# A change to a kernel

A Trainium2 kernel in Tile. Each change is traced through the code before it is run; then its result is given, and at the end why.

## The inputs

From the reference program:

~~~python
D_MODEL = 1024
BATCH = 1
SEQ = 2048
DEPTH = 1
CHUNK = 64
D_MIX = 2 * D_MODEL
SSD_WIDTH = D_MIX // 2
SSD_HEAD_DIM = 64
SSD_HEADS = SSD_WIDTH // SSD_HEAD_DIM
SSD_GROUPS = 2
SSD_STATE = 128
SSD_CONV = 4
SSD_XBC = SSD_WIDTH + 2 * SSD_GROUPS * SSD_STATE
ML_WIDTH = D_MIX - SSD_WIDTH
ML_HEADS = 8
ML_HEAD_DIM = ML_WIDTH // ML_HEADS
ML_CONV = 4
IN_COLS = (SSD_WIDTH + SSD_XBC + SSD_HEADS) + (4 * ML_WIDTH + 2 * ML_HEADS)
MOE_GROUPS = 4
EXPERTS_PER_GROUP = 8
N_EXPERTS = MOE_GROUPS * EXPERTS_PER_GROUP
TOP_K = 2
D_EXPERT = D_MODEL // 2
EPS = 1e-6
STAB_INIT = -1e30
kernel_name = "hybrid_ssd_mlstm_hiermoe_block"
_drawn_inputs = setup_inputs
def setup_inputs(seed: int = 0) -> dict:
    key = jax.random.key(seed)
    ks = jax.random.split(key, 26)
    nrm = lambda k, s, sc: jax.random.normal(k, s, jnp.float32) * sc
    dt0 = jnp.exp(jax.random.uniform(ks[6], (DEPTH, SSD_HEADS), jnp.float32, math.log(1e-3), math.log(1e-1)))
    return {
        "x": jax.random.normal(ks[0], (BATCH, SEQ, D_MODEL), jnp.float32),
        "norm1_w": 1.0 + nrm(ks[1], (DEPTH, D_MODEL), 0.02),
        "w_in": nrm(ks[2], (DEPTH, D_MODEL, IN_COLS), D_MODEL ** -0.5),
        "ssd_conv_w": nrm(ks[3], (DEPTH, SSD_CONV, SSD_XBC), SSD_CONV ** -0.5),
        "ssd_conv_b": nrm(ks[4], (DEPTH, SSD_XBC), 0.02),
        "ssd_dt_bias": dt0 + jnp.log(-jnp.expm1(-dt0)),
        "ssd_a_log": jnp.log(jax.random.uniform(ks[5], (DEPTH, SSD_HEADS), jnp.float32, 1.0, 16.0)),
        "ssd_d": 1.0 + nrm(ks[7], (DEPTH, SSD_HEADS), 0.1),
        "ssd_norm_w": 1.0 + nrm(ks[8], (DEPTH, SSD_WIDTH), 0.02),
        "ml_conv_w": nrm(ks[9], (DEPTH, ML_CONV, 2 * ML_WIDTH), ML_CONV ** -0.5),
        "ml_conv_b": nrm(ks[10], (DEPTH, 2 * ML_WIDTH), 0.02),
        "ml_i_bias": nrm(ks[11], (DEPTH, ML_HEADS), 0.1),
        "ml_f_bias": 3.0 + 3.0 * jax.random.uniform(ks[12], (DEPTH, ML_HEADS), jnp.float32),
        "ml_norm_w": 1.0 + nrm(ks[13], (DEPTH, ML_WIDTH), 0.02),
        "w_out": nrm(ks[14], (DEPTH, D_MIX, D_MODEL), D_MIX ** -0.5),
        "norm2_w": 1.0 + nrm(ks[15], (DEPTH, D_MODEL), 0.02),
        "router_g_w": nrm(ks[16], (DEPTH, D_MODEL, MOE_GROUPS), D_MODEL ** -0.5),
        "router_g_b": nrm(ks[17], (DEPTH, MOE_GROUPS), 0.01),
        "router_e_w": nrm(ks[18], (DEPTH, D_MODEL, N_EXPERTS), D_MODEL ** -0.5),
        "router_e_b": nrm(ks[19], (DEPTH, N_EXPERTS), 0.01),
        "exp_w_gate": nrm(ks[20], (DEPTH, N_EXPERTS, D_MODEL, D_EXPERT), D_MODEL ** -0.5),
        "exp_w_up": nrm(ks[21], (DEPTH, N_EXPERTS, D_MODEL, D_EXPERT), D_MODEL ** -0.5),
        "exp_w_down": nrm(ks[22], (DEPTH, N_EXPERTS, D_EXPERT, D_MODEL), D_EXPERT ** -0.5),
        "norm_f_w": 1.0 + nrm(ks[23], (D_MODEL,), 0.02),
    }
def setup_inputs(seed=0):
    import zlib
    import numpy as np
    out = dict(_drawn_inputs(seed))
    spreads = {}
    factors = {'ssd_norm_w': 10.332,
     'ml_conv_b': 4.011,
     'ml_i_bias': 64.0,
     'ml_norm_w': 16.059,
     'router_g_b': 28.155,
     'router_e_b': 19.045,
     'norm_f_w': 8.469,
     'norm2_w': 4.923}
    for name, (base, spread) in spreads.items():
        noise = np.random.default_rng([zlib.crc32(name.encode()), seed]).standard_normal(out[name].shape)
        drawn = base * np.exp(spread * noise) if base else spread * noise
        out[name] = __import__('jax').numpy.asarray(drawn.astype(out[name].dtype))
    for name, factor in factors.items():
        out[name] = (out[name] * factor).astype(out[name].dtype)
    return out
~~~

## The kernel

This version passes the check below. Parts that the changes do not touch are left out, as marked.

~~~python
from contextlib import ExitStack
from itertools import chain, islice
import concourse.bass as bass
import concourse.tile as tile
from concourse import mybir
from concourse._compat import with_exitstack
F32 = mybir.dt.float32
F32R = mybir.dt.float32r
I32 = mybir.dt.int32
U32 = mybir.dt.uint32
AF = mybir.ActivationFunctionType
OP = mybir.AluOpType
PSUM = bass.MemoryType.PSUM
DRAM = bass.MemoryType.DRAM
D = 1024
S = 2048
T = 512
NB = S // T
L = 128
NC = T // L
KD = D // 128
SH = 16
MH = 8
NE = 32
ASIDE = (4, 5, 6, 7, 24, 25, 26, 27)
NG = 4
NL = NE + NG
GE = NE // NG
FE = 512
EPS = 1e-6
NEG = -1e30
Z0, X0, B0, DT0, Q0, K0, V0, O0, I0 = 0, 1024, 2048, 2560, 2576, 3600, 4624, 5648, 6672
KSCALE = 128 ** -0.5
# ... lines 34 to 39 stand in the diff
    return ap.to_broadcast(shape)
@with_exitstack
def hybrid_block_kernel(ctx, tc, x, norm1_w, w_in, ssd_conv_w, ssd_conv_b, ssd_dt_bias, ssd_a_log,
                        ssd_d, ssd_norm_w, ml_conv_w, ml_conv_b, ml_i_bias, ml_f_bias, ml_norm_w,
                        w_out, norm2_w, router_g_w, router_g_b, router_e_w, router_e_b,
                        exp_w_gate, exp_w_up, exp_w_down, norm_f_w, out, nblk=NB, dbg=None):
    nc = tc.nc
    V, A, G, PE = nc.vector, nc.scalar, nc.gpsimd, nc.tensor
    dbg = dbg or {}
    consts = ctx.enter_context(tc.tile_pool(name="consts", bufs=1))
    dram = ctx.enter_context(tc.tile_pool(name="dram", bufs=1, space=DRAM))
    x1d = dram.tile([S, D], F32, name="x1d")
    accd = dram.tile([S, D], F32, name="accd")
    rx, mx = ExitStack(), ExitStack()
    rt = rx.enter_context(tc.tile_pool(name="rt", bufs=1, side="right"))
    ps_s = ctx.enter_context(tc.tile_pool(name="ps_s", bufs=2, space=PSUM))
    ps_y = ctx.enter_context(tc.tile_pool(name="ps_y", bufs=2, space=PSUM))
    pers = mx.enter_context(tc.tile_pool(name="pers", bufs=1))
    hp = mx.enter_context(tc.tile_pool(name="hp", bufs=2))
    ring = mx.enter_context(tc.tile_pool(name="ring", bufs=6))
    blk = mx.enter_context(tc.tile_pool(name="blk", bufs=1))
    gcol = mx.enter_context(tc.tile_pool(name="gcol", bufs=2))
    wp = mx.enter_context(tc.tile_pool(name="wp", bufs=2))
    tmp = mx.enter_context(tc.tile_pool(name="tmp", bufs=2))
    ps_acc = mx.enter_context(tc.tile_pool(name="ps_acc", bufs=4, space=PSUM))
    def sc(shape, name):
        return ps_s.tile(shape, F32, name=name, tag="sc")
    def x_load(b):
        xt = []
        for i in range(4):
            if i % 2 == 0:
                xi = ring.tile([128, 2, D], F32, name="xi", tag="ring")
            nc.sync.dma_start(xi[:, i % 2, :], x[b * T + i * 128:b * T + i * 128 + 128, :])
            xt.append(xi[:, i % 2, :])
        return xt
    x0 = x_load(0)
    it = tmp.tile([128, 128], I32, name="it", tag="ta")
    G.iota(it, pattern=[[1, 128]], base=0, channel_multiplier=-1)
    ident = consts.tile([128, 128], F32, name="ident")
    V.tensor_scalar(ident, it, 0.0, None, op0=OP.is_equal)
    tri = pers.tile([128, 128], F32, name="tri")
    V.tensor_scalar(tri, it, 0.0, None, op0=OP.is_ge)
    neg = pers.tile([128, 128], F32, name="neg")
    V.tensor_scalar(neg, tri, 1.0, -NEG, op0=OP.subtract, op1=OP.mult)
    ones = consts.tile([128, 128], F32, name="ones")
    V.memset(ones, 1.0)
    selA = pers.tile([128, 24], F32R, name="selA")
    V.tensor_tensor(selA[:, 0:16], ident[:, 0:16], ident[:, 32:48], op=OP.add)
    V.tensor_tensor(selA[:, 16:24], ident[:, 64:72], ident[:, 96:104], op=OP.add)
    selB = pers.tile([64, 8], F32R, name="selB")
    V.tensor_tensor(selB, ident[0:64, 0:8], ident[0:64, 32:40], op=OP.add)
    tris = consts.tile([128, 128], F32, name="tris")
    V.tensor_scalar(tris, it, 0.0, None, op0=OP.is_gt)
    eio = consts.tile([128, NE], F32, name="eio")
    G.iota(eio, pattern=[[1, NE]], base=0, channel_multiplier=0, allow_small_or_imprecise_dtypes=True)
    gio = consts.tile([128, NE], F32, name="gio")
    G.iota(gio, pattern=[[1, NG], [0, NE // NG]], base=0, channel_multiplier=0,
           allow_small_or_imprecise_dtypes=True)
    tio = consts.tile([128, S // 128], F32, name="tio")
    G.iota(tio, pattern=[[128, S // 128]], base=0, channel_multiplier=1, allow_small_or_imprecise_dtypes=True)
# ... lines 100 to 106 stand in the diff
    dco = pers.tile([128, SH], F32, name="dco")
    wg = pers.tile([128, KD, 64], F32R, name="wg")
    selg = pers.tile([64, 32], F32, name="selg")
    V.tensor_tensor(selg, ident[0:64, 0:32], ident[0:64, 32:64], op=OP.add)
    wr = consts.tile([128, KD, 36], F32, name="wr")
    rb = consts.tile([128, 36], F32, name="rb")
    CW_S, CW_M, CB_S, CB_M, N1, NS, NM, N2 = 0, 48, 112, 124, 140, 148, 156, 164
    if True:
        rows = tmp.tile([128, 2, 128], F32, name="rows", tag="th", bufs=3)
        V.memset(rows, 0.0)
        def prow(at, src, n):
            r, j = at % 124, at // 124
            G.dma_start(rows[r:r + n, j, :], src)
        prow(CW_S, ssd_conv_w.rearrange("k (t p) -> (k t) p", p=128), 48)
        prow(CW_M, ml_conv_w.rearrange("k (t p) -> (k t) p", p=128), 64)
        prow(CB_S, ssd_conv_b.rearrange("o (t p) -> (o t) p", p=128), 12)
        prow(CB_M, ml_conv_b.rearrange("o (t p) -> (o t) p", p=128), 16)
        prow(N1, norm1_w.rearrange("o (t p) -> (o t) p", p=128), 8)
        prow(NS, ssd_norm_w.rearrange("o (t p) -> (o t) p", p=128), 8)
        prow(NM, ml_norm_w.rearrange("o (t p) -> (o t) p", p=128), 8)
        prow(N2, norm2_w.rearrange("o (t p) -> (o t) p", p=128), 8)
        for j, w in ((0, 124), (1, 48)):
            pp = sc([128, 128], "pp")
            PE.transpose(pp[:, :w], rows[:w, j, :], ident[:w, :w])
            V.tensor_copy(pcol[:, j * 124:j * 124 + w], pp[:, :w])
        V.tensor_scalar(pcol[:, 0:N1], pcol[:, 0:N1], 0.5, None, op0=OP.mult)
        V.tensor_scalar(pcol[:, NM:NM + 8], pcol[:, NM:NM + 8], 0.5, None, op0=OP.mult)
        def brow(dst, src):
            nc.sync.dma_start(dst, src.to_broadcast([128, src.shape[1]]))
# ... lines 136 to 158 left out
    def rsqrt_steps(pool, o, v, n, pool_engine=False):
        s = pool.tile([128, n], I32, name="rs_i", tag="rs_i", bufs=2)
        V.tensor_scalar(s, v.bitcast(I32), -0.5, float(0x5F3759DF), op0=OP.mult, op1=OP.add)
        yield
        r = s.bitcast(F32)
        t = pool.tile([128, n], F32, name="rs_t", tag="rs_t", bufs=2)
        for i in range(3):
            if pool_engine:
                G.tensor_tensor(t, r, r, op=OP.mult)
                G.tensor_tensor(t, t, v, op=OP.mult)
                G.tensor_scalar(t, t, -0.5, 1.5, op0=OP.mult, op1=OP.add)
                G.tensor_tensor(o, t, r, op=OP.mult)
                r = o
                continue
            V.tensor_tensor(t, r, r, op=OP.mult)
            yield
            V.scalar_tensor_tensor(t, t, -0.5, v, op0=OP.mult, op1=OP.mult)
            yield
            V.scalar_tensor_tensor(o, t, 1.5, r, op0=OP.add, op1=OP.mult)
            yield
            r = o
    def rsqrt(pool, o, v, n):
        for _ in rsqrt_steps(pool, o, v, n):
            pass
    hist = pers.tile([128, 28, 3], F32, name="hist")
    G.memset(hist, 0.0)
    st = pers.tile([128, 2, T], F32, name="st")
    G.memset(st, 0.0)
    cst = pers.tile([128, MH, 129], F32, name="cst")
    G.memset(cst, 0.0)
# ... lines 189 to 196 left out
    def split(hi, lo, src, w=None):
        if w is None:
# ... lines 199 to 204 left out
    def wpieces(w, r0, nk, c0, scale=None):
        for kp in range(nk // 2):
            raw = wp.tile([128, 2, T], F32, name="raw", tag="raw")
            a = r0 + kp * 256
            loads.append(nc.sync.dma_start(raw, w[a:a + 256, c0:c0 + T].rearrange("(k p) c -> p k c", p=128)))
            for k in range(2):
                hi = wp.tile([128, T], F32R, name="whi", tag="whi", bufs=WB)
                lo = wp.tile([128, T], F32R, name="wlo", tag="wlo", bufs=WB)
                sw = None if scale is None else pcol[:, scale + 2 * kp + k:scale + 2 * kp + k + 1]
                split(hi, lo, raw[:, k, :], sw)
                yield 2 * kp + k, hi, lo
    def accs():
        return [ps_acc.tile([128, T], F32, name="acc", tag="acc") for _ in range(4)]
    def product(kind, w, r0, nk, c0, src, scale=None, side=iter(())):
        acc = accs()
        ps = wpieces(w, r0, nk, c0, scale)
        for k0 in range(0, nk, 2):
            two = [next(ps), next(ps)]
            for i in range(4):
# ... lines 224 to 233 left out
                with tc.issue_after(mm.ins):
                    next(side, None)
        return acc
    def conv(ps, ct, dest):
# ... lines 238 to 240 left out
        G.tensor_copy(raw[:, 0:3], hist[:, ct, :])
        A.copy(raw[:, 3:], ps)
        h = G.tensor_copy(hist[:, ct, :], raw[:, T:T + 3])
# ... lines 244 to 250 left out
        if aside:
            A.activation(t, raw[:, 0:T], AF.Identity, scale=w[0])
            G.tensor_tensor(a, a, t, op=OP.add)
# ... lines 254 to 256 left out
        V.scalar_tensor_tensor(dest, t, 1.0, a, op0=OP.add, op1=OP.mult)
    def spaced(steps, first, every=1):
        for _ in range(first):
            yield
        for _ in steps:
            for _ in range(every):
                yield
    def whole(steps):
        for _ in steps:
            pass
    def h_prep(xt, hs):
# ... lines 268 to 277 left out
        V.tensor_scalar(sst, sst, 1.0 / D, EPS, op0=OP.mult, op1=OP.add)
        rsqrt(gcol, rst, sst, 4)
        for i in range(4):
# ... lines 281 to 284 left out
            for q in range(2):
# ... lines 286 to 291 left out
                yield
    def gates1(hs, to):
        gp = ps_y.tile([64, T], F32, name="gp", tag="py")
        for k in range(KD):
            for n in range(2):
                PE.matmul(gp, wg[:, k, :], hs[k][n], start=k + n == 0, stop=k + n == KD)
            if k % 2:
                yield
        gs = tmp.tile([64, T], F32, name="gs", tag="cacc")
        A.copy(gs, gp)
        gt = sc([128, NC, 32], "gt")
        for c in range(NC):
            PE.matmul(gt[:, c, :], gs[:, c * L:c * L + L], selg, start=True, stop=True)
        yield
        gg = gcol.tile([128, NC, 32], F32, name="gg")
        V.tensor_tensor(gg, gt, bc(gb[:, None, :], [128, NC, 32]), op=OP.add)
# ... lines 308 to 314 left out
        V.tensor_scalar(sd, sy, 2.0, None, op0=OP.add)
        V.reciprocal(sd, sd)
        V.tensor_tensor(sy, sy, sd, op=OP.mult)
        V.tensor_tensor(sd, sy, sy, op=OP.mult)
        sq = rt.tile([128, NC, 24], F32, name="sq")
        V.tensor_scalar(sq, sd, 1.0 / 17, None, op0=OP.mult)
        for d in (15, 13, 11, 9, 7, 5, 3):
            V.scalar_tensor_tensor(sq, sq, 1.0 / d, sd, op0=OP.add, op1=OP.mult)
        V.scalar_tensor_tensor(sq, sq, 1.0, sy, op0=OP.add, op1=OP.mult)
        V.tensor_scalar(sa, sa, 0.0, None, op0=OP.max)
        dt = gcol.tile([128, NC, 24], F32, name="dt")
        V.scalar_tensor_tensor(dt, sq, 2.0, sa, op0=OP.mult, op1=OP.add)
# ... lines 327 to 329 left out
    def gates2(gg, dt, ad, to):
# ... lines 331 to 334 left out
        yield
# ... lines 336 to 352 left out
        def split_rows(dst, at, n, src):
            A.copy(dst[at:at + n], src)
            V.tensor_tensor(dst[at + 32:at + 32 + n], src, dst[at:at + n].bitcast(F32), op=OP.subtract)
        split_rows(br1, 0, 16, to_rows(cum[:, :, 0:16], 16, "ra"))
        yield
        lf = tmp.tile([8, T], F32, name="lf", tag="cacc")
        A.copy(lf, to_rows(ad[:, :, 16:24], 8, "rl"))
# ... lines 360 to 363 left out
        yield
# ... lines 365 to 372 left out
        yield
# ... lines 374 to 380 left out
    def route_half(n, x1, r, alloc):
# ... lines 382 to 386 left out
        for i in range(5):
# ... lines 388 to 395 left out
            if prev is not None:
# ... lines 397 to 399 left out
            yield
# ... lines 401 to 404 left out
    def route(b, r):
        sq = rt.tile([128, 4], F32, name="rsq")
# ... lines 407 to 409 left out
        V.tensor_tensor(sq, r["s2"][:, :, 0], r["s2"][:, :, 1], op=OP.add)
        V.tensor_scalar(sq, sq, 1.0 / D, EPS, op0=OP.mult, op1=OP.add)
        rsqrt(rt, r2, sq, 4)
# ... lines 413 to 425 left out
        V.tensor_reduce(pg, ge, axis=mybir.AxisListType.X, op=OP.add)
        V.reciprocal(pg, pg)
        em = rt.tile([128, 4, NE], F32, name="em", tag="em")
        V.tensor_tensor(em, bc(gio[:, None, :], [128, 4, NE]), bc(gi[:, :, None], [128, 4, NE]), op=OP.is_equal)
# ... lines 430 to 436 left out
        V.tensor_scalar(ei[:, :, 2], gi, float(NE), None, op0=OP.add)
        gt = rt.tile([128, 4, 2], F32, name="gates")
# ... lines 439 to 442 left out
        V.tensor_scalar(sm, ex, 1.0, None, op0=OP.add)
        V.reciprocal(sm, sm)
        V.tensor_tensor(gt[:, :, 0], sm, pg, op=OP.mult)
        V.tensor_tensor(gt[:, :, 1], gt[:, :, 0], ex, op=OP.mult)
        oh = rt.tile([128, 2, 4, NE], F32, name="oh")
        for n in range(2):
            V.tensor_tensor(oh[:, n], bc(eio[:, None, :], [128, 4, NE]), bc(ei[:, :, n:n + 1], [128, 4, NE]),
                            op=OP.is_equal)
        ob = rt.tile([128, 4, NL], F32, name="ob", tag="em")
        V.tensor_tensor(ob[:, :, 0:NE], oh[:, 0], oh[:, 1], op=OP.add)
        V.tensor_tensor(ob[:, :, NE:], bc(eio[:, None, 0:NG], [128, 4, NG]), bc(gi[:, :, None], [128, 4, NG]),
                        op=OP.is_equal)
        pre = rt.tile([128, 5, NL], F32, name="pre")
        V.tensor_copy(pre[:, 0, :], ohs)
        for i in range(4):
            V.tensor_tensor(pre[:, i + 1, :], pre[:, i, :], ob[:, i, :], op=OP.add)
        pr = sc([128, 4, NL], "pr")
        PE.matmul(pr.rearrange("p i e -> p (i e)"), ones, pre[:, 0:4, :].rearrange("p i e -> p (i e)"),
                  start=True, stop=False)
        PE.matmul(pr.rearrange("p i e -> p (i e)"), tris, ob.rearrange("p i e -> p (i e)"), start=False, stop=True)
        V.tensor_copy(ohs, pre[:, 4, :])
        rk = rt.tile([128, 4, 3], F32, name="rk")
        for n in range(2):
            V.tensor_tensor(oh[:, n], oh[:, n], pr[:, :, 0:NE], op=OP.mult)
            V.tensor_reduce(rk[:, :, n], oh[:, n], axis=mybir.AxisListType.X, op=OP.add)
        V.tensor_tensor(ge, ob[:, :, NE:], pr[:, :, NE:], op=OP.mult)
        V.tensor_reduce(rk[:, :, 2], ge, axis=mybir.AxisListType.X, op=OP.add)
        sl = rt.tile([128, 4, 3], I32, name="sl")
        V.scalar_tensor_tensor(sl, ei, float(S), rk, op0=OP.mult, op1=OP.add)
        tk = tio[:, 4 * b:4 * b + 4]
        en = rt.tile([128, 4, 3, 8], I32, name="ent")
        G.memset(en, 0)
        ef = en.bitcast(F32)
        V.tensor_copy(en[:, :, :, 0], bc(tk[:, :, None], [128, 4, 3]))
        last = V.tensor_tensor(ef[:, :, 0:2, 4], gt, bc(r2[:, :, None], [128, 4, 2]), op=OP.mult)
        V.tensor_copy(ef[:, :, 0:2, 3], bc(r2[:, :, None], [128, 4, 2]))
        if b == nblk - 1:
            pc = sc([1, NL], "pcnt")
# ... lines 481 to 489 stand in the diff
                                 in_=en[:, i, n, :], in_offset=None)
        for o in scat[1:]:
            tc.declare_no_dep(d.ins, o.ins, reason="other entries")
        after(d, scat[:1])
        scat.append(d)
    def stores(o, t0, x1):
        for i in range(4):
            with tc.issue_after(loads[-1].ins):
                nc.sync.dma_start(o[t0 + i * 128:t0 + i * 128 + 128, :], x1[:, i, :])
            yield
    def scaled(x1, alloc):
        for n in range(2):
            n2 = alloc([128, T], F32, name="n2", tag="cacc")
            nc.sync.dma_start(n2, norm2_w[:, n * T:n * T + T].to_broadcast([128, T]))
            for i in range(4):
                xh = x1[:, i, n * T:n * T + T]
                G.tensor_tensor(xh, xh, n2, op=OP.mult)
                yield
    def routed(b, x1, rs):
        yield from route_half(1, x1, rs, tmp.tile)
        _, en, sl = route(b, rs)
        todo.extend((en, sl, i, n) for i in range(4) for n in range(3))
    def after(d, ds):
        for o in ds:
            tc.add_manual_dep(d.ins, o.ins.name, mybir.DependencyInfo(
                mybir.DependencyClass.Sync, mybir.DependencyReason.DATA), reason="the lists")
    scat, todo = [], []
    def moe(x1, rs):
        me = ExitStack()
        wr_ = me.enter_context(tc.tile_pool(name="m_raw", bufs=RAW, reuse_waits="tile"))
        wk = me.enter_context(tc.tile_pool(name="m_w", bufs=WK, reuse_waits="tile"))
        pa = me.enter_context(tc.tile_pool(name="m_pa", bufs=4, space=PSUM, reuse_waits="tile"))
        seq = list(range(NE))
        def piece(raw):
            hi = wk.tile([128, 2, T], F32R, name="hi", tag="hi")
            lo = wk.tile([128, 2, T], F32R, name="lo", tag="lo")
            A.copy(hi, raw)
            V.tensor_tensor(lo, raw, hi.bitcast(F32), op=OP.subtract)
            return [(hi[:, k, :], lo[:, k, :]) for k in range(2)]
        def load(w, e, r, c):
            raw = wr_.tile([128, 2, T], F32, name="mraw", tag="mraw")
            w = w[e] if isinstance(e, int) else w[bass.ds(e, 1)].rearrange("o r c -> (o r) c")
            loads.append(nc.sync.dma_start(raw, w[r:r + 256, c:c + T].rearrange("(k p) c -> p k c", p=128)))
            return raw
        def up_pieces(e):
            for kp in range(KD // 2):
                for w in (exp_w_gate, exp_w_up):
                    yield piece(load(w, e, kp * 256, 0))
        def down_pieces(e):
            for n in range(2):
                for fp in range(2):
                    yield piece(load(exp_w_down, e, fp * 256, n * T))
# ... lines 542 to 547 stand in the diff
        ahead, rest = [], stream()
        def feed(n):
            ahead.extend(islice(rest, max(n, 0)))
        def pull(n):
            feed(n - len(ahead))
            w = ahead[:n]
            del ahead[:n]
            return w
        with tc.tile_pool(name="m_r", bufs=2, side="right", reuse_waits="tile") as mr:
            whole(route_half(1, x1, rs, mr.tile))
            whole(scaled(x1, mr.tile))
            whole(stores(x1d, S - T, x1))
            last, en, sl = route(nblk - 1, rs)
            for n in range(3):
                for i in range(4):
                    enlist(en, sl, i, n)
        with tc.issue_after(last[0].ins), tc.issue_after(last[1].ins):
            feed(FIRST)
        rx.close()
        mp = me.enter_context(tc.tile_pool(name="m_x", bufs=2, reuse_waits="tile"))
        nf = mp.tile([128, D], F32, name="nf", bufs=1)
        nc.sync.dma_start(nf, norm_f_w.to_broadcast([128, D]))
        xgs = [mp.tile([128, D], F32, name="xg%d" % t, bufs=1) for t in range(2)]
        pvs = [mp.tile([128, D], F32, name="pv%d" % t, bufs=1) for t in range(2)]
        fs = [mp.tile([128, D], F32, name="f%d" % t, bufs=1) for t in range(2)]
        pas = [[pa.tile([128, T], F32, name="%s%d" % (n, t), bufs=1) for n in ("pg", "pu")] for t in range(2)]
        pys = [ps_y.tile([128, T], F32, name="pyd%d" % t, tag="py") for t in range(2)]
        for t in xgs:
            V.memset(t, 0.0)
        def gather(dst, src, en):
            return G.indirect_dma_start(out=dst, out_offset=None, in_=src,
                                        in_offset=bass.IndirectOffsetOnAxis(ap=en[:, 0:1], axis=0),
                                        bounds_check=S - 1, oob_is_err=False)
        def pair(n, name):
            return [mp.tile([128, n, 128], F32R, name=name + p) for p in "hl"]
        def turn(dst, src):
            hi, lo = dst
            for q in range(hi.shape[1] // 4):
# ... lines 586 to 589 left out
        def entry(at):
            en = mp.tile([128, 8], I32, name="en", bufs=10)
            after(nc.sync.dma_start(en, lst[at, :]), scat)
            return en
        def passes(p, x, k, w, first, last):
            for n, (a, ww) in enumerate(((x[0], w[0]), (x[1], w[0]), (x[0], w[1]))):
                PE.matmul(p, a[:, k, :], ww, start=first and n == 0, stop=last and n == 2)
        def up(t, x, w, k0):
            for i, ww in enumerate(w):
                k = k0 + i // 2
                passes(pas[t][i % 2], x, k, ww, k == 0, k == KD - 1)
        def both(p, x, k, w, first, last):
            one = [(p, x[0][:, k, :], w[0]), (p[0:64], x[0][:, k, 0:64], w[1])]
            for n, (o, a, ww) in enumerate(one[::-1] if last else one):
                PE.matmul(o, a, ww, start=first and n == 0, stop=last and n == 1)
        def up_half(x, w, k0):
            for i, ww in enumerate(w):
                k = k0 + i // 2
                both(pas[1][i % 2], x, k, ww, k == 0, k == KD - 1)
        def act_half(h, en):
            rs, gr = en.bitcast(F32)[0:64, 3:4], en.bitcast(F32)[0:64, 4:5]
            u = mp.tile([64, T], F32, name="u", bufs=1)
            pg, pu = pas[1]
            A.copy(h[0:64], pg[64:128])
            A.activation(u, pu[64:128], AF.Copy, scale=gr)
            V.tensor_tensor(h[0:64], pg[0:64], h[0:64], op=OP.add)
            V.scalar_tensor_tensor(u, pu[0:64], gr, u, op0=OP.mult, op1=OP.add)
            A.activation(h[0:64], h[0:64], AF.Silu, scale=rs)
            G.tensor_tensor(h[0:64], u, h[0:64], op=OP.mult)
        def turn_half(dst, src, n):
            p = sc([128, n, 64], "mt")
# ... lines 621 to 651 stand in the diff
                                        compute_op=OP.add)
        puts, ends = [], []
        def apart(d, ds):
            for o in ds:
                tc.declare_no_dep(d.ins, o.ins, reason="rows of other tokens")
        def puti(i, t):
            d = add(t, ens[i][t])
            apart(d, [o for j, o in puts if j == i or j // GE != i // GE])
            apart(d, [o for j, o in ends if j != i // GE])
            puts.append((i, d))
        def pull_up():
            u = pull(4)
            return [p[k] for i in range(0, 4, 2) for k in range(2) for p in u[i:i + 2]]
        def pull_down():
            return [p for u in pull(2) for p in u]
        def more(n):
            feed(min(n, WK - len(ahead)))
        order = ExitStack()
        order.enter_context(tc.manual_schedule())
        ens, ns, xs, hs, ht = {}, {}, {}, {}, {}
        def entries(i):
            ens[i] = [entry(slice(seq[i] * S + t * 128, seq[i] * S + t * 128 + 128)) for t in range(2)]
            ns[i] = nc.values_load(cnt[0:1, seq[i]:seq[i] + 1], engines=ENGS, min_val=0, max_val=S // 64)
        def fetch(i):
            d = gather(xgs[0], x1d, ens[i][0])
            with tc.If(ns[i] > 2):
                gather(xgs[1], x1d, ens[i][1])
# ... lines 679 to 684 left out
        for t in pvs:
            G.memset(t, 0.0)
        turn(xs[0][0], xgs[0])
        with tc.If(ns[0] > 2):
            with tc.If(ns[0] < 4) as c:
                turn_half(xs[0][1], xgs[1], KD)
            with c.Else():
                turn(xs[0][1], xgs[1])
        n = len(loads)
        more(WK)
        after(loads[n], [d])
        fetch(1)
        sq = mp.tile([128, 2], F32, name="sq", bufs=1)
        V.memset(sq, 1.0)
        for t in fs:
            V.memset(t, 0.0)
        r = mp.tile([128, 2], F32, name="r", bufs=1)
        fen = {}
        def group_rows(g, q):
            for t in range(2):
                fen[t] = mp.tile([128, 8], I32, name="fen%d" % t, bufs=2)
                at = (NE + g) * S + (2 * q + t) * 128
                after(nc.sync.dma_start(fen[t], lst[at:at + 128, :]), scat)
            with tc.If(ngs[g] > 2 * q):
                for t in range(2):
                    d = gather(fs[t], accd, fen[t])
                    apart(d, [o for j, o in puts if j // GE != g])
                    ends.append((g, d))
        def group_norm(g, q):
            with tc.If(ngs[g] > 2 * q):
# ... lines 715 to 728 stand in the diff
        def group(i):
            return (i - 2) // GE - 1, (i - 2) % GE
        def group_count(i):
            g, q = group(i)
            if q == 0:
# ... lines 734 to 746 stand in the diff
                        half()
                    with c.Else():
                        full()
            def upper(t, q):
                if t == 0:
                    w[:] = pull_up()
                    up(0, xs[i][0], w, q)
                else:
                    whole_or_half(i, lambda: up(1, xs[i][1], w, q), lambda: up_half(xs[i][1], w, q))
            def act1():
                whole_or_half(i, lambda: act(1, hs[i][1], ens[i][1]), lambda: act_half(hs[i][1], ens[i][1]))
            def turn_h():
                ht[j] = [pair(4, "h") for t in range(2)]
                turn(ht[j][0], hs[j][0])
            def act0():
                hs[i] = [mp.tile([128, T], F32, name="h") for t in range(2)]
                act(0, hs[i][0], ens[i][0])
            def turn_x():
# ... lines 765 to 778 stand in the diff
                    puti(j, 1)
            return dict(
                E=(i + 2 < NE, lambda: entries(i + 2)), F=(i + 2 < NE, lambda: fetch(i + 2)),
                A=(cur, lambda: upper(0, 0)), B=(cur, lambda: upper(1, 0)), C=(cur, lambda: upper(0, KD // 2)),
                D=(cur, lambda: upper(1, KD // 2)), b=(cur, act1), a=(cur, act0), X=(i + 1 < NE, turn_x),
                Y=(i + 1 < NE, lambda: whole_or_half(i + 1, lambda: turn(xs[i + 1][1], xgs[1]),
                                                     lambda: turn_half(xs[i + 1][1], xgs[1], KD))),
                H=(late, turn_h), K=(late, lambda: whole_or_half(j, lambda: turn(ht[j][1], hs[j][1]),
# ... lines 787 to 797 stand in the diff
                ok, f = acts[c]
# ... lines 799 to 811 stand in the diff
                    wu = list(up_pieces(e))
                    wu = [p[k] for i in range(0, KD, 2) for k in range(2) for p in wu[i:i + 2]]
                    wd = [p for u in down_pieces(e) for p in u]
                    with tc.For_i(2, nt, 1) as t:
                        en = entry(bass.ds(t * 128 + e * S, 128))
                        gather(xgs[0], x1d, en)
                        x, h, hp = pair(KD, "x"), mp.tile([128, T], F32, name="h"), pair(4, "h")
                        turn(x, xgs[0])
                        up(0, x, wu, 0)
                        act(0, h, en)
                        turn(hp, h)
                        for n in range(2):
                            down(0, hp, wd[4 * n:4 * n + 4], n)
                        add(0, en)
            with tc.For_i(0, S // 128, 1) as t:
# ... lines 827 to 833 stand in the diff
    whole(h_prep(x0, hs))
    g1, gate, side, store = [], [], iter(()), iter(())
    whole(gates1(hs, g1))
    whole(gates2(*g1, gate))
    for b in range(nblk):
        t0 = b * T
        dt, cum, eacs, etot, dec, vs, enm = gate
        def hsrc(k, hs=hs):
            return hs[k]
        acc = product("c", w_in, 0, KD, B0, hsrc, N1, side)
        whole(side)
        bn, ct, cbm = [], [], []
        bt = []
        for j in range(4):
            g = j % 2
            if j < 2:
                t = tmp.tile([128, T], F32, name="bt", tag="m", bufs=3)
                bt.append(t)
            else:
                t = blk.tile([128, T], F32, name="ct%d" % g)
                ct.append(t)
            conv(acc[j], 8 + j, t)
        def bc_turn():
            for g in range(2):
                p = sc([128, NC, 128], "tb")
                for c in range(NC):
                    PE.transpose(p[:, c, :], bt[g][:, c * L:c * L + L], ident)
                t = blk.tile([128, NC, 128], F32, name="bn%d" % g)
                A.copy(t, p)
                bn.append(t)
                yield
# ... lines 865 to 870 left out
                cbm.append(t)
                yield
        def ssd_x(g, side=iter(())):
            acc = product("c", w_in, 0, KD, X0 + g * T, hsrc, N1, side)
            whole(side)
# ... lines 876 to 888 left out
        def ssd_scan(g, xs):
            hg = slice(8 * g, 8 * g + 8)
            for half in range(2):
                py = [ps_y.tile([128, T], F32, name="py", tag="py") for _ in range(2)]
                xd = []
                for ci in range(2):
                    c = 2 * half + ci
                    t = tmp.tile([128, T], F32, name="xd", tag="ta")
                    G.tensor_tensor(v64(t), v64(xs[:, c, :]), h64(dt[:, c, hg]), op=OP.mult)
                    xd.append(t)
# ... lines 899 to 918 left out
                for ci in range(2):
                    c = 2 * half + ci
                    xe = tmp.tile([128, T], F32, name="xe", tag="tb")
                    G.tensor_tensor(v64(xe), v64(xd[ci]), h64(dec[:, c, hg]), op=OP.mult)
# ... lines 923 to 931 left out
                    G.tensor_tensor(v64(xs[:, c, :]), v64(xs[:, c, :]), h64(dco[:, hg]), op=OP.mult)
                    G.tensor_tensor(xs[:, c, :], xs[:, c, :], y, op=OP.add)
        def transposed(src, nw, to):
# ... lines 935 to 937 left out
            for j in range(4):
# ... lines 939 to 945 left out
                yield
        x1 = rt.tile([128, 4, D], F32, name="x1")
# ... lines 948 to 970 left out
        def ml_qk(c0, ct0, u, side=iter(())):
            dst = ring.tile([128, 4, T], F32, name="qk", tag="ring")
            acc = product("c", w_in, 0, KD, c0 + u * T, hsrc, N1, side)
            whole(side)
            for j in range(4):
                conv(acc[j], ct0 + 4 * u + j, dst[:, j])
            return dst
        def ml_v(u):
            v = ring.tile([128, NC, 4, 129], F32, name="v", tag="ring")
            G.memset(v[:, :, :, 128:129], 1.0)
# ... lines 981 to 1045 left out
        def ml_gate(u, v, side=iter(())):
            acc = product("t", w_in, 0, KD, O0 + u * T, hsrc, N1, side)
            whole(side)
# ... lines 1049 to 1055 left out
        if b == 0:
            pad = tmp.tile([128, 32, 8], I32, name="pad", tag="th", bufs=3)
            G.memset(pad, 0)
            G.memset(pad[:, :, 0:1], S)
            scat.append(G.dma_start(lst.rearrange("(p a b) w -> p a (b w)", p=128, b=32),
                        bc(pad.rearrange("p b w -> p (b w)")[:, None, :], [128, NL * S // 128 // 32, 256])))
# ... lines 1062 to 1089 left out
        whole(side)
# ... lines 1091 to 1094 left out
        whole(side)
        side = route_half(0, x1, rs, tmp.tile)
        out_quarter(3, *m1, halves=(1,), side=side)
        whole(side)
        store = stores(accd, t0, x1)
        if more:
            store = chain(store, scaled(x1, tmp.tile), stores(x1d, t0, x1))
        else:
            whole(store)
# ... lines 1104 to 1113 left out
def kernel(**inputs):
    import numpy as _np
    import concourse.bacc as _bacc
    from concourse.bass_utils import run_bass_kernel_spmd as _run
    nc = _bacc.Bacc("TRN2", target_bir_lowering=False, num_devices=1)
    arrays, args = {}, []
    for name in _INS:
# ... lines 1121 to 1124 left out
        args.append(nc.dram_tensor(f"in_{name}_dram", a.shape, mybir.dt.from_np(a.dtype), kind="ExternalInput").ap())
    args.append(nc.dram_tensor("out_0_dram", (S, D), F32, kind="ExternalOutput").ap())
# ... lines 1127 to 1129 left out
    return _np.asarray(r.results[0]["out_0_dram"]).reshape(1, S, D)
~~~

## The check

Each version is built for the chip and then run in the instruction-level simulator with its race detector on. The run must end, and the outputs must be finite and agree with the reference within bounds. A version can fail by a data race, a semaphore race, a deadlock, NaN or inf, wrong values, a read of memory that it has not written, or a refusal by the build. The simulator fills memory that was never written with NaN and refuses most reads of bytes that still belong to an earlier tile. Tile gives a tile its slot at its first write; tiles of one tag take their slots in the order in which the code first writes them, while other ready work may be reordered; a deadlock over slots is found when the kernel is built.

## Change 1, to the kernel above

~~~diff
--- before.py
+++ after.py
@@ -34,6 +34,8 @@
 RAW, WK = 6, 14
 ENGS = (mybir.EngineType.PE, mybir.EngineType.Activation, mybir.EngineType.DVE, mybir.EngineType.Pool)
 ORDER = '.A.EB.HKC..r.Xa..D.b.dYePFsg..Qm'
+LAST = '.H.Kd.e.PgQtA.B.C.ua.D.b', 'HvKwdepxgq'
+NQ = 4
 FIRST, START = 5, 10
 WB = 5
 def bc(ap, shape):
@@ -100,7 +102,7 @@
     lst = dram.tile([NL * S, 8], I32, name="lst")
     ohs = consts.tile([128, NL], F32, name="ohs")
     V.memset(ohs, 0.0)
-    cnt = consts.tile([1, 2 * NL + 1], I32, name="cnt")
+    cnt = consts.tile([1, 2 * NL + 2], I32, name="cnt")
     pcol = consts.tile([128, 172], F32, name="pcol")
     gb = pers.tile([128, 32], F32, name="gb")
     coef = pers.tile([128, 24], F32, name="coef")
@@ -481,9 +483,12 @@
             PE.matmul(pc, ones[:, 0:1], ohs, start=True, stop=True)
             V.tensor_scalar(cnt[:, 0:NL], pc, 63.0, None, op0=OP.add)
             V.tensor_scalar(cnt[:, NL:2 * NL], pc, 127.0, None, op0=OP.add)
-            V.tensor_reduce(cnt[:, 2 * NL:], cnt[:, NL:NL + NE], axis=mybir.AxisListType.X, op=OP.max)
+            V.tensor_reduce(cnt[:, 2 * NL:2 * NL + 1], cnt[:, NL:NL + NE], axis=mybir.AxisListType.X, op=OP.max)
+            V.tensor_reduce(cnt[:, 2 * NL + 1:], cnt[:, NL + NE:2 * NL], axis=mybir.AxisListType.X, op=OP.max)
             V.tensor_scalar(cnt[:, 0:NL], cnt[:, 0:NL], 6, None, op0=OP.arith_shift_right)
             V.tensor_scalar(cnt[:, NL:], cnt[:, NL:], 7, None, op0=OP.arith_shift_right)
+            V.scalar_tensor_tensor(cnt[:, 2 * NL + 1:], cnt[:, 2 * NL:2 * NL + 1], float(2 * NQ - 2),
+                                   cnt[:, 2 * NL + 1:], op0=OP.add, op1=OP.max)
         return (last, lexp), en, sl
     def enlist(en, sl, i, n):
         d = G.indirect_dma_start(out=lst, out_offset=bass.IndirectOffsetOnAxis(ap=sl[:, i, n:n + 1], axis=0),
@@ -542,6 +547,10 @@
         def stream():
             yield from up_pieces(seq[0])
             for i, e in enumerate(seq):
+                if i == NE - 2:
+                    yield from down_pieces(e)
+                    yield from up_pieces(seq[i + 1])
+                    continue
                 if i + 1 < NE:
                     yield from up_pieces(seq[i + 1])
                 yield from down_pieces(e)
@@ -621,31 +630,36 @@
             for k in range(n):
                 PE.transpose(p[:, k, :], src[0:64, k * 128:k * 128 + 128], ident[0:64, 0:64])
             split(dst[0][:, :, 0:64], dst[0][:, :, 64:128], p)
-        def down_half(h, w, n):
+        def down_half(h, w, n, g=None):
             for f, ww in enumerate(w):
                 both(pys[n], h, f, ww, f == 0, f == 3)
             pv = pvs[1][0:64, n * T:n * T + T]
             A.copy(pv, pys[n][64:128])
+            if g is not None:
+                V.tensor_tensor(pv, pv, g[0:64, n * T:n * T + T], op=OP.add)
             V.tensor_tensor(pv, pys[n][0:64], pv, op=OP.add)
         def act(t, h, en):
             ef = en.bitcast(F32)
             A.activation(h, pas[t][0], AF.Silu, scale=ef[:, 3:4])
             V.scalar_tensor_tensor(h, pas[t][1], ef[:, 4:5], h, op0=OP.mult, op1=OP.mult)
-        def down(t, h, w, n):
+        def down(t, h, w, n, g=None):
             for f, ww in enumerate(w):
                 passes(pys[n], h, f, ww, f == 0, f == 3)
             pv = pvs[t][:, n * T:n * T + T]
-            if n == 0:
+            if g is not None:
+                V.tensor_tensor(pv, pys[n], g[:, n * T:n * T + T], op=OP.add)
+            elif n == 0:
                 A.copy(pv, pys[n])
             else:
                 V.tensor_copy(pv, pys[n])
         def square(f, sq):
             o = mp.tile([128, D], F32, name="o", bufs=1)
             A.activation(o, f, AF.Square, accum_out=sq)
-        def norm(r, sq):
-            v = mp.tile([128, 2], F32, name="v")
+        def norm(r, sq, pool_engine=True):
+            n = sq.shape[1]
+            v = mp.tile([128, n], F32, name="v%d" % n)
             V.tensor_scalar(v, sq, 1.0 / D, EPS, op0=OP.mult, op1=OP.add)
-            whole(rsqrt_steps(mp, r, v, 2, True))
+            whole(rsqrt_steps(mp, r, v, n, pool_engine))
         def add(t, en):
             return G.indirect_dma_start(out=accd, out_offset=bass.IndirectOffsetOnAxis(ap=en[:, 0:1], axis=0),
                                         in_=pvs[t], in_offset=None, bounds_check=S - 1, oob_is_err=False,
@@ -715,14 +729,16 @@
                 for t in range(2):
                     square(fs[t], sq[:, t:t + 1])
                 norm(r, sq)
-        def scale_rows(t):
-            V.scalar_tensor_tensor(fs[t], fs[t], r[:, t:t + 1], nf, op0=OP.mult, op1=OP.mult)
+        def scale_rows(o, f, r):
+            V.scalar_tensor_tensor(o, f, r, nf, op0=OP.mult, op1=OP.mult)
+        def to_out(f, at):
+            return G.indirect_dma_start(out=out, out_offset=bass.IndirectOffsetOnAxis(ap=at, axis=0),
+                                        in_=f, in_offset=None, bounds_check=S - 1, oob_is_err=False)
         def group_out(g, q):
             with tc.If(ngs[g] > 2 * q):
                 for t in range(2):
-                    scale_rows(t)
-                    d = G.indirect_dma_start(out=out, out_offset=bass.IndirectOffsetOnAxis(ap=fen[t][:, 0:1], axis=0),
-                                             in_=fs[t], in_offset=None, bounds_check=S - 1, oob_is_err=False)
+                    scale_rows(fs[t], fs[t], r[:, t:t + 1])
+                    d = to_out(fs[t], fen[t][:, 0:1])
                     apart(d, outs)
                     outs.append(d)
         outs, ngs = [], {}
@@ -734,13 +750,62 @@
                 ngs[g] = nc.values_load(cnt[0:1, NL + NE + g:NL + NE + g + 1], engines=ENGS, min_val=0,
                                         max_val=S // 128)
             group_rows(g, q)
+        gl = NG - 1
+        sql, rl = (mp.tile([128, 2 * NQ], F32, name=n, bufs=1) for n in ("sql", "rl"))
+        enl = mp.tile([128, 2 * NQ, 8], I32, name="enl", bufs=1)
+        fl, gt = [], []
+        def last_entries():
+            at = (NE + gl) * S
+            after(nc.sync.dma_start(enl, lst[at:at + 2 * NQ * 128, :].rearrange("(t p) w -> p t w", p=128)), scat)
+        def last_gather(dst, at):
+            d = gather(dst, accd, at)
+            apart(d, [o for j, o in puts if j // GE != gl])
+        def last_rows():
+            for t in range(2):
+                gt.append(wr_.tile([128, D], F32, name="mraw", tag="mraw"))
+                last_gather(gt[t], ens[NE - 1][t])
+            for t in range(2 * NQ - 2):
+                fl.append(fs[t] if t < 2 else wr_.tile([128, D], F32, name="mraw", tag="mraw"))
+                last_gather(fl[t], enl[:, t, :])
+        def last_norm():
+            n = len(fl)
+            for t in range(n):
+                square(fl[t], sql[:, t:t + 1])
+            norm(rl[:, 0:n], sql[:, 0:n], False)
+        def last_out(ts):
+            for t in ts:
+                scale_rows(fl[t], fl[t], rl[:, t:t + 1])
+                d = to_out(fl[t], enl[:, t, 0:1])
+                apart(d, outs)
+                outs.append(d)
+        def last_more():
+            n = 2 * NQ - 2
+            ng = nc.values_load(cnt[0:1, NL + NE + gl:NL + NE + gl + 1], engines=ENGS, min_val=0, max_val=S // 128)
+            with tc.If(ng > n):
+                for t in range(2):
+                    last_gather(fs[t], enl[:, n + t, :])
+                    square(fs[t], sql[:, n + t:n + t + 1])
+                norm(r, sql[:, n:n + 2], False)
+                for t in range(2):
+                    scale_rows(fs[t], fs[t], r[:, t:t + 1])
+                    d = to_out(fs[t], enl[:, n + t, 0:1])
+                    apart(d, outs)
+        def expert_out(t):
+            square(pvs[t], sq[:, t:t + 1])
+            norm(r[:, t:t + 1], sq[:, t:t + 1], False)
+            scale_rows(gt[t], pvs[t], r[:, t:t + 1])
+            to_out(gt[t], ens[NE - 1][t][:, 0:1])
+        def expert_out1():
+            with tc.If(ns[NE - 1] > 2):
+                expert_out(1)
         def parts(i):
             j = i - 1
             late, cur = i > 0, i < NE
             if i + 1 < NE:
                 xs[i + 1] = [pair(KD, "x") for t in range(2)]
             w, wd = [], []
-            fin = 0 <= group(i)[0] < NG - 1
+            fin = 0 <= group(i)[0] < NG - 1 and group(i)[1] < NQ
+            rows = (lambda t: gt[t]) if j == NE - 1 else lambda t: None
             def whole_or_half(k, full, half):
                 with tc.If(ns[k] > 2):
                     with tc.If(ns[k] < 4) as c:
@@ -765,14 +830,14 @@
                 turn(xs[i + 1][0], xgs[0])
             def downer(n):
                 wd.extend(pull_down())
-                down(0, ht[j][0], wd[4 * n:], n)
+                down(0, ht[j][0], wd[4 * n:], n, rows(0))
             def down_second():
                 def full():
                     for n in range(2):
-                        down(1, ht[j][1], wd[4 * n:4 * n + 4], n)
+                        down(1, ht[j][1], wd[4 * n:4 * n + 4], n, rows(1))
                 def half():
                     for n in range(2):
-                        down_half(ht[j][1], wd[4 * n:4 * n + 4], n)
+                        down_half(ht[j][1], wd[4 * n:4 * n + 4], n, rows(1))
                 whole_or_half(j, full, half)
             def put1():
                 with tc.If(ns[j] > 2):
@@ -787,11 +852,16 @@
                                                                lambda: turn_half(ht[j][1], hs[j][1], 4))),
                 d=(late, lambda: downer(0)), e=(late, lambda: downer(1)), g=(late, down_second),
                 P=(late, lambda: puti(j, 0)), Q=(late, put1), r=(fin, lambda: group_count(i)),
-                s=(fin, lambda: group_norm(*group(i))), m=(fin, lambda: group_out(*group(i))))
+                s=(fin, lambda: group_norm(*group(i))), m=(fin, lambda: group_out(*group(i))), t=(True, last_rows), u=(True, last_norm),
+                v=(True, lambda: last_out((0, 1))), w=(True, lambda: last_out((2, 3))),
+                x=(True, lambda: (last_out((4, 5)), last_more())), p=(True, lambda: expert_out(0)),
+                q=(True, expert_out1))
         held = 0
         for i in range(NE + 1):
             acts = parts(i)
-            for c in ORDER:
+            if i == NE - 2:
+                last_entries()
+            for c in ORDER if i < NE - 1 else LAST[i - NE + 1]:
                 if c == ".":
                     feed(min(1, WK - len(ahead) - held))
                     continue
@@ -799,13 +869,12 @@
                 if ok:
                     f()
                     held += {"A": 4, "C": 4, "d": 2, "e": 2, "B": -4, "D": -4, "g": -4}.get(c, 0)
-        for i in range(NE + 2, NE + 2 + GE):
-            group_count(i)
-            group_norm(*group(i))
-            group_out(*group(i))
         order.close()
-        nmax = nc.values_load(cnt[0:1, 2 * NL:2 * NL + 1], min_val=0, max_val=S // 128)
-        with tc.If(nmax > 2):
+        more_flag = nc.values_load(cnt[0:1, 2 * NL + 1:2 * NL + 2], min_val=0, max_val=S // 128 + 2 * NQ)
+        with tc.If(more_flag > 2 * NQ):
+            for t in range(2):
+                G.indirect_dma_start(out=accd, out_offset=bass.IndirectOffsetOnAxis(ap=ens[NE - 1][t][:, 0:1], axis=0),
+                                     in_=pvs[t], in_offset=None, bounds_check=S - 1, oob_is_err=False)
             for e in range(NE):
                 nt = nc.values_load(cnt[0:1, NL + e:NL + e + 1], min_val=0, max_val=S // 128)
                 with tc.If(nt > 2):
@@ -827,7 +896,7 @@
                 nc.sync.dma_start(fs[0], accd[bass.ds(t * 128, 128), :])
                 square(fs[0], sq[:, 0:1])
                 norm(r, sq)
-                scale_rows(0)
+                scale_rows(fs[0], fs[0], r[:, 0:1])
                 nc.sync.dma_start(out[bass.ds(t * 128, 128), :], fs[0])
         me.close()
     hs = []
~~~

### Trace

1. The hunks, in order.
 - Constants: `LAST` holds two order strings and `NQ = 4`. `RAW, WK = 6, 14` is unchanged.
 - `cnt` grows to `2 * NL + 2` = 74 columns.
 - `route`: a second max goes to column 73, then a `scalar_tensor_tensor` on column 73.
 - `stream`: at i = 30, `down_pieces(30)` comes before `up_pieces(31)`.
 - `down_half`, `down`: an optional addend `g`.
 - `norm`: width from `sq`, and a Vector or Pool choice.
 - `scale_rows`, `to_out`, `group_out`: refactored.
 - `last_*`, `expert_out*`: new tiles `sql`, `rl`, `enl`, and six tiles of tag "mraw" from `wr_`.
 - `parts`: `fin` is limited to q < 4, and `rows` supplies the addend.
 - Actions t, u, v, w, x, p, q are added. The main loop uses `LAST` for i = 31 and 32.
 - The tail loop over the last group goes. The fallback is taken on `more_flag > 2 * NQ`, and first adds `pvs` to `accd`.

2. Counts. NL = 36, so columns 36..67 are experts and 68..71 groups. Column 72 is the expert max and column 73 the group max, both of count + 127. `cnt[:, NL:]` shifted by 7 turns both into tiles. Column 73 then becomes max(expert tiles + 6, group tiles). It exceeds 8 exactly when an expert has more than 2 tiles or a group more than 8. The bound is 16 + 8 = 24 and the largest value is 22. The flag is right.

3. Does the stream order match the pulls? `ORDER` has A and C (up i) before d and e (down i-1). `LAST[0]` has d and e before A and C. Pulls run ... up 30, down 29, down 30, up 31, down 31. The stream yields `up_pieces(30)`, `down_pieces(29)` at i = 29, then down 30 and up 31 at i = 30, then down 31. They agree.

4. Are the loads all issued when t takes its slots? A unit is one `piece`: 8 per expert for up, 4 for down, 384 in all. `more(WK)` brings `ahead` to 14.
 - i = 0: A leaves 10 with held 4, B clears held, one dot gives 11. C leaves 7 with held 4, and dots give 9 and 10, then are capped. D clears held and the dots return it to 14. Fed: 8.
 - i = 1: likewise up to 12, then d and e leave 8, g clears held, and two dots give 10. Fed: 8.
 - i = 2: dot 11; A 7; dot 8; dot 9; C 5; dots to 10 (5 + 5 with held 4 never exceeds 14); D; dots to 12; d and e to 8; dots to 10. All 12 dots feed.
 - i = 2 to 30 repeat this: 29 × 12 = 348. Total fed is 14 + 8 + 8 + 348 = 378, leaving 6.

5. i = 31, `'.H.Kd.e.PgQtA.B.C.ua.D.b'`: dot 11, dot 12, d to 10 with held 2, dot 11, e to 9 with held 4, dot 10 (14 - 9 - 4 = 1). That is 4 more, so 382 are fed when `t` runs. Two units, the second half of down 31, are still to be loaded.

6. What does t hold? `last_rows` makes `gt[0]`, `gt[1]`, and for t in 2..5 four `fl` tiles, all `wr_.tile(..., tag="mraw")`; `fl[0]`, `fl[1]` are `fs`. That is 2 + 4 = 6 tiles, and `wr_` has `bufs=RAW`, six slots. Each is 4096 bytes per partition, as [128, 2, T] F32 is, so size is no issue. Every slot is taken by the gathers.

7. Next in the code: A pulls 4 (`ahead` 6, held 4), and the following dot gives min(1, 14 - 6 - 4) = 1. So `load` asks for a seventh "mraw" tile. Whose release can it use?
 - `gt[0]`, `gt[1]`: read by `down` at d, e, g and rewritten in `expert_out` at p and q, all in i = 32.
 - `fl[2]`, `fl[3]`: last read by `to_out` at w in i = 32.
 - `fl[4]`, `fl[5]`: at x in i = 32.
 Every one lies after this load in the code.

8. Could reordering save it? Were the load free to slide, w comes before e, which first needs those two units, so a legal order might exist. But this section sits inside `order.enter_context(tc.manual_schedule())`, which reads as fixing the order written; its implementation is not printed. In that order `piece` puts `A.copy(hi, raw)` on ScalarE and the `lo` subtraction on VectorE right behind the load. The squares of u (`A.activation(o, f, AF.Square...)`) and `scale_rows` of w stand later on those same queues. The Trainium skill's PSUM page says the ScalarE and VectorE queues are strict FIFO. So the copy waits for the load, the load for `fl[2]`, and `fl[2]` for instructions behind the copy. This is a cycle over slots.

9. Do the older loads ever meet this? Before the change each raw tile is read only by its own `piece`, whose two readers precede the next `load`, so six slots always free up. The new tiles are the first to live across later loads.

10. Second suspicion: unfilled rows. `gather` uses `bounds_check=S - 1, oob_is_err=False` and `lst` is padded with S, so padded rows are presumably left unwritten. `xgs` and `fs` have memsets for this; `gt` and `fl[2:]` have none. A group of about 512 tokens fills 4 tiles, so `fl[4]` and `fl[5]` would hold old weight bytes, and `square(fl[t], ...)` reads all 128 rows. `down` likewise adds all rows of `gt[0]`. This would be a read of an earlier tile's data, if reached and if the check counts those rows as unwritten.

11. The rest, briefly. `V.tensor_tensor(pv, pys[n], g...)` has one PSUM input, which is legal. In `down_half`, `pv` and `g` are both SBUF at partition 0. `rl` and `sql` are written column by column before `norm` reads 0..5. `last_more` writes `sql` columns 6 and 7 before reading them. In the fallback `pvs` carries only the last expert's own contribution plus the gathered rows, and writing it plainly to `accd` restores the sum. None of these fails.

12. Weighing. The slot cycle is met when the kernel is built, on the order as written, and needs no data. The unwritten rows of step 10 would be met only in simulation. The remaining doubt is whether the scheduler could slide the two loads past w. The forecast is a deadlock over the "mraw" slots.

Verdict before the run: it deadlocks (chance of passing: 7 in 100).

### Result

The version deadlocked.

~~~text
DeadlockException: Deadlock detected!
Tile mraw_31335 (needed by I-31336, InstDMACopy from kernel.py::537) is waiting for a slot of tag 'mraw' (without tag= or offset=, a tile's tag is its name) of pool 'm_raw' (bufs=6); all of that tag's slots are held by mraw_31281, mraw_31285, mraw_31295, mraw_31299, mraw_31303, mraw_31307.
If the tiles on a line above must be live at the same time, raise bufs= for their tag or give some of them another tag.
  line 1196, in kernel: with tile.TileContext(nc) as tc:
~~~

## Trying a fix

Steps 5 to 8 found it: mraw_31335 is the load after A; the six named holders are t's tiles. Two dots before t issue both remaining loads while wk has four free slots. If the check counts them as unwritten, Step 10's rows need memsets. Also, x after p overwrites expert 31's output rows.

~~~diff
--- before.py
+++ after.py
@@ -35,5 +35,5 @@
 ENGS = (mybir.EngineType.PE, mybir.EngineType.Activation, mybir.EngineType.DVE, mybir.EngineType.Pool)
 ORDER = '.A.EB.HKC..r.Xa..D.b.dYePFsg..Qm'
-LAST = '.H.Kd.e.PgQtA.B.C.ua.D.b', 'HvKwdepxgq'
+LAST = '.H.Kd.e.PgQ..tA.B.C.ua.D.b', 'HvKwdexpgq'
 NQ = 4
 FIRST, START = 5, 10
@@ -764,7 +764,10 @@
             for t in range(2):
                 gt.append(wr_.tile([128, D], F32, name="mraw", tag="mraw"))
+                G.memset(gt[t], 0.0)
                 last_gather(gt[t], ens[NE - 1][t])
             for t in range(2 * NQ - 2):
                 fl.append(fs[t] if t < 2 else wr_.tile([128, D], F32, name="mraw", tag="mraw"))
+                if t > 1:
+                    G.memset(fl[t], 0.0)
                 last_gather(fl[t], enl[:, t, :])
         def last_norm():
~~~

At t, 384 of 384 units are loaded; ahead is 12 of WK's 14 and the later dots find the stream empty, so t's six tiles block nothing. Zeroed rows stay finite and are skipped by to_out. With x first, expert_out writes last, also for tokens past group row 512. The remaining risk is a race at the new gathers, hidden until now. Chance of passing: 77 in 100.

The patched version passed the check.

The run confirms that the slots now suffice; the patched version was not run on a chip. The patch cures the fault; each gather into `gt` and `fl[2:]` now also waits for its memset. `xgs` is idle from t on until the fallback and could hold `gt` instead.

The patched version has both the memsets and the swap, so its pass leaves "Step 10's rows need memsets" unproven. "overwrites expert 31's output rows" holds only for tile 0's tokens at group row 512 or later.

## Why change 1 failed

The deciding rule comes from the message: a tile needs a free slot among its tag's `bufs`. A slot comes free only after its tile's last use, and under `tc.manual_schedule()`, whose code is not printed, the deadlock shows that the load was not moved behind those uses.

Before the change each raw tile had only its own `piece` as reader, ahead of the next load.

On a chip. The build stops while the instructions are being ordered, so no program exists and nothing reaches a chip.

The trace in hindsight. Steps 4 to 8 decided it, step 7 above all.

Step 1, "first adds `pvs` to `accd`": that indirect DMA has no `compute_op`, so it overwrites the rows, as step 11 says.

Step 4, "dots give 9 and 10": from 7 they give 8, 9 and 10; the total of 8 fed stands.

Step 11, "`rl` and `sql` are written column by column": only `sql` is, by `square`; `rl[:, 0:n]` is the output of `norm`. The step also passes over the order of `p` and `x`: `last_out((4, 5))` can write a token's row again, without expert 31's share, after `expert_out(0)` wrote it. That needs a token of tile 0 at group row 512 or later; no run shows whether these inputs have one.

Step 10, "This would be a read of an earlier tile's data": the two results here do not settle it.

Step 8 guessed at `manual_schedule`; the result settles the doubt about sliding the loads.

To carry over. When new long-lived tiles borrow the tag of a prefetch stream under a manual schedule, count the stream's units fed by then, and check that no later load needs one of the slots that those tiles hold before their last uses.
